# A change to a kernel

A Trainium2 kernel in raw Bass. Each change is traced through the code before it is run; then its result is given, and at the end why.

## The inputs

From the reference program:

~~~python
D_MODEL = 1024
BATCH = 1
SEQ = 512
DEPTH = 1
EPS = 1e-6
NEG = -1e30
A_HEADS = 8
A_KV_HEADS = 2
A_HEAD_DIM = 64
WINDOW = 128
BLOCK = 128
N_BUCKETS = 32
MAX_DISTANCE = 128
B_HEADS = 8
Q_LORA = 384
KV_LORA = 256
NOPE_DIM = 64
ROPE_DIM = 32
V_DIM = 64
ROPE_THETA = 10000.0
A_WIDTH = A_HEADS * A_HEAD_DIM
B_WIDTH = B_HEADS * V_DIM
MIX_WIDTH = A_WIDTH + B_WIDTH
IN_SPLITS = (A_WIDTH, A_KV_HEADS * A_HEAD_DIM, A_KV_HEADS * A_HEAD_DIM, Q_LORA, KV_LORA, ROPE_DIM)
IN_WIDTH = sum(IN_SPLITS)
N_EXPERTS = 16
EXPERT_FF = 1024
CAPACITY_FACTOR = 2
GRID_W = 64
CTX_LEN = 256
N_MIXERS = 2
A_HEADS_2 = 4
A_DK = 128
A_DV = 256
N_DIR = 2
CHUNK = 64
D_FF = 2816
A_PROJ = 2 * A_HEADS_2 * A_DK + A_HEADS_2 * A_DV + D_MODEL + 2 * N_DIR * A_HEADS_2
N_A = sum(1 for i in range(DEPTH) if i % N_MIXERS == 0)
N_B = DEPTH - N_A
_drawn_inputs = setup_inputs
def setup_inputs(seed=0):
    out = dict(first_inputs(seed))
    for name, value in second_inputs(seed + 1).items():
        if name != "x":
            out[name + "_2"] = value
    return out
def setup_inputs(seed=0):
    import zlib
    import numpy as np
    out = dict(_drawn_inputs(seed))
    spreads = {}
    factors = {'a_sink': 8.0,
     'b_mod_2': 3.183,
     'g_mix_2': 3.853,
     'g_ffn_2': 5.35,
     'a_head_gain_2': 8.0,
     'f_b_conv_2': 8.0}
    for name, (base, spread) in spreads.items():
        noise = np.random.default_rng([zlib.crc32(name.encode()), seed]).standard_normal(out[name].shape)
        drawn = base * np.exp(spread * noise) if base else spread * noise
        out[name] = __import__('jax').numpy.asarray(drawn.astype(out[name].dtype))
    for name, factor in factors.items():
        out[name] = (out[name] * factor).astype(out[name].dtype)
    return out
~~~

## The kernel

This version passes the check below. Parts that the changes do not touch are left out, as marked.

~~~python
from contextlib import ExitStack
import math
import numpy as np
import concourse.bass as bass
from concourse import mybir
F32 = mybir.dt.float32
F32R = mybir.dt.float32r
ALU = mybir.AluOpType
ACT = mybir.ActivationFunctionType
AX = mybir.AxisListType
P = 128
S = 512
D = 1024
NT = S // P
KD = D // P
HALF = 512
# ... lines 17 to 33 left out
SLOT = 2048
RINGN = 16
# ... lines 36 to 45 left out
SHARED = {
# ... lines 47 to 49 left out
    "pe_route": "pe_wo pe_h2T pe_lp pe_lg pe_affT pe_posT",
# ... lines 51 to 74 left out
    "act_ctx": "ssqc rscs xc hcT vc",
# ... lines 76 to 81 left out
class Marks:
# ... lines 83 to 90 left out
    def inc(self, name, key=0, by=1):
        shared = SEM_OF.get(name, name)
        self.count[shared] = self.count.get(shared, 0) + by
        self.here[name, key] = self.count[shared]
        return self.sem(name), by
    def at(self, name, key=0):
        return self.sem(name), self.value(name, key)
    def value(self, name, key):
        assert not self.known or (name, key) in self.known, (name, key)
# ... lines 100 to 123 left out
def program(nc, I, out, known):
# ... lines 125 to 129 left out
    with ctx:
        M = Marks(nc, ctx, known)
        inc, at = M.inc, M.at
        base = -(-nc.sbuf_base // 32) * 32
        SB = ctx.enter_context(nc.sbuf_tensor("sb", [P, WORDS], F32))
# ... lines 135 to 144 left out
        def sb(off, *shape):
            n = int(np.prod(shape))
            v = SB[:, off:off + n]
            if len(shape) == 2:
                return v.rearrange("p (a b) -> p a b", a=shape[0])
            if len(shape) == 3:
                return v.rearrange("p (a b c) -> p a b c", a=shape[0], b=shape[1])
            return v
        def view(v, *shape):
            return v.rearrange("p (a b) -> p a b", a=shape[0])
        def bank(b, n=HALF):
            return PS[:, b * HALF:b * HALF + n]
# ... lines 157 to 196 left out
        assert where[0] <= T16, where[0] - T16
        hot, outside, bvec = modrow[:, 0, :], modrow[:, 1, :], modrow[:, 2, :]
        w_in, w_in_lo, w_in_hi = (view(v[:, 0:KD * 1440], KD) for v in (RAW, R_LOW, R_MID))
        w_qb = sb(W_QB, 3, 768)
        w_kvb = sb(W_KVB, 2, 1024)
        w_o = view(place("raw_o", W_O, KD * D, F32)[:, :], KD)
        w_mod = [sb(o, 3072) for o in (0, 3072, 6144, W_O, W_O + 3072)]
        x_res = sb(XR, NT, D)
        xT_hi = [place(f"r_xhi{k}", T16 + k * S, S, F32R) for k in range(KD)]
        xT_lo = [place(f"r_xlo{k}", QKV + k * S, S, F32R) for k in range(KD)]
        junk = sb(QKV + 7168, D)
        zsq = sb(XR, NT, QKW)
        zqk = sb(Z, NT, QKW)
        zr = sb(Z + NT * QKW, NT, ZR)
        cqT = sb(Z, 5, S)
        qTa = sb(QKV, 4, S)
        kz = sb(QKV + 2048, 2, S)
        bias = sb(QKV + 4096, AH, 384)
        pA = sb(XR, 8, 384)
        ptA = sb(T16 + 2048, 4, 384)
        oT = view(place("x_ot", T16, KD * S, F32)[:, :], KD)
        wo_hi, wo_lo = view(R_LOW[:, 0:KD * D], KD), view(R_MID[:, 4096:4096 + KD * D], KD)
        oT_hi = [R_LOW[:, 8192 + k * S:8192 + (k + 1) * S] for k in range(4)] \
            + [place(f"r_oh{k}", o, S, F32R)[:, :] for k, o in enumerate((Z + 4096, Z + 4608, Z + 5120, SPARE))]
        oT_lo = [R_TOP[:, k * S:(k + 1) * S] for k in range(KD)]
        qb = sb(QKV, NT, 768)
        kb = sb(QKV + 3072, NT, 768)
        vb = sb(QKV + 6144, NT, 512)
        pB = [sb(o, S) for o in (SPARE, SPARE + S, SPARE + 2 * S, Z + 4096)]
        pT = [[sb(XR + 2048 * g + 1024 * e, NT, 256) for e in range(2)] for g in range(2)]
        sqB = [sb(XR + 2560, 1280), sb(XR + 1024, 1280)]
        rope_t = sb(XR, 4 * 128)
        qkT_hi, qkT_lo = ([[place(f"r_{part}{j}{h}", o + 1024 * n + 512 * j, S, F32R)[0:BW, :] for j in range(2)]
                           for h, o in enumerate((Z, Z + 2048, RING + 6 * SLOT, RING + 7 * SLOT))] for n, part in enumerate(("bh", "bl")))
        sqA = sb(9216, 2, 4, P)
        sumO = sb(10240, 2, S)
        sqG = sb(11264, 2, 256)
        rO = mxA[:, 0:8]
        h2 = sb(Z, NT, D)
        h2T = sb(QKV + 4096, 2, KD, P)
        g2row = sb(QKV + 6144, D)
        junk2 = sb(SPARE + 512, D)
        lpart = [sb(SPARE + 1536 + P * i, P) for i in range(2)]
        lsel = max8.rearrange("p a b -> p (a b)")
        wr_g = csil
        rows16 = sb(Z + 4096, 2, S)
        scan16, work = rows16[0:16, 0, :], rows16[0:16, 1, :]
        sel = sb(SPARE, S)[0:16, :]
# ... lines 245 to 250 stand in the diff
        h2lo = [place(f"r_h2lo{t}", Z + t * D, D, F32R) for t in range(NT)]
        xeT = sb(Z + 4096, 2, KD, CAP)
        YEHI, YE = QKV + 4096, QKV + 5120
        yehi = place("r_yehi", YEHI, D, F32R)
        yelo = place("r_yelo", YE, D, F32R)
        ye = sb(YE, D)
        xe = place("x_rows", YEHI, D, F32)
        actT = [sb(Z + 4096, 4, P), sb(Z + 5120, 4, P)]
        GT = place("r_gt", SPARE, S, F32R)
        sil = act = sb(SPARE + 512, S)
        onehot = view(place("r_onehot", SPARE + 1024, NT * P, F32R)[:, :], NT)
        MDX = MDV + 1
        vm = sb(12288, 6 * MH, MDX).rearrange("p (t h) c -> p t h c", h=MH)
        kTm = sb(18456, MH, S)
        qTm = sb(20504, MH, S)
        kr = sb(MODROW, MH, NT, MDK)
        krc = sb(SPARE, NCT, MH * MDK)
# ... lines 268 to 274 stand in the diff
        Mn_lo = place("r_mnl", QKV + 6656, S, F32R)[0:36, :]
        ident_r = place("r_id", QKV + 7680, 40, F32R)[0:36, :]
        refs = sb(QKV + 7936, 7, 36)[0:36, :, :]
        gates = sb(Z, 5, ALLN)
        osig = sb(Z, NT, D)
        xs = sb(T16, NT, D)
        ym = sb(T16, NT, D)
        decay = [sb(QKV + 4096, 2, S), sb(QKV, 2, S)]
        qs = [sb(QKV + 5120, 2, S), sb(QKV + 1024, 2, S)]
        kp = [sb(o, 2 * 5, MDK).rearrange("p (d t) c -> p d t c", d=2) for o in (Z + 4096, QKV + 2048)]
        def state_at(h, d, i):
            n = 4 * d + i
            if n == 7:
                return sb(SPARE + 1024 + MDX * (h % 2), MDX)
            return sb((22552, 8192)[h % 2] + MDX * n, MDX)
        ccol, floor = (v.rearrange("p (n d h) -> p n d h", n=NT, d=2) for v in (negA, sumA))
        smalls = st2.rearrange("p a t h -> p (a t h)")
        acol = smalls[:, 0:48].rearrange("p (t d h) -> p t d h", t=6, d=2)
        refcol = smalls[:, 48:80].rearrange("p (i d h) -> p i d h", i=4, d=2)
        gcolm = st.rearrange("p t c -> p (t c)")[:, 0:24].rearrange("p (i d h) -> p i d h", i=3, d=2)
        rM = mxA
        rsv = rs.rearrange("p (n h) -> p n h", h=MH)
        bmrow = sb(QKV + 7168, 2, HALF)
        GATE_AT = [(m // 4, m % 4, n) for n, m in enumerate((4, 5, 10, 11))]
        ga_b = sb(QKV, 2, D)
        gfin = sb(QKV + 2048, D)
        conv = view(CONV[:, :], 3, S)
        def b_unit(u):
            g, j = divmod(u, 4)
            return 2 * (g // 2) + j // 2, 2 * (g % 2) + j % 2
        def a_width(b):
            return (2 if b // 2 in (0, NT - 1) else 3) * P
        PROJ = [("k", 0), ("k", 1), ("q", 0), ("q", 1)] + [("v", j) for j in range(4)] + [("o", j) for j in range(4)]
        def p_raw(n):
            return RAW[:, n % 3 * 2048:(n % 3 + 1) * 2048]
        def p_lo(n):
            return R_LOW[:, n % 3 * 2048:(n % 3 + 1) * 2048]
        def p_hi(n):
            return R_LOW[:, 6144 + n % 3 * 2048:6144 + (n % 3 + 1) * 2048]
        def proj_end(n):
            kind, j = PROJ[n]
            if kind in "vo":
                return ("pe_" + kind, (j // 2, 5 if kind == "v" else 3)) if j % 2 else ("pe_" + kind + "h", j // 2)
            return {"k": ("pe_kc", (j, 1)), "q": ("pe_ql", 2 * j + 1)}[kind]
        hT_hi = [R_H[:, k * S:(k + 1) * S] for k in range(KD)]
        hT_lo, hT_x = ([place(f"r_h{n}{k}", T16 + k * S, S, dt)[:, :] for k in range(KD)] for n, dt in (("l", F32R), ("x", F32)))
# ... lines 321 to 361 left out
        bank_of = {}
        EXPERT_ORDER = [("g", 0), ("u", 0), ("g", 1), ("u", 1), ("y", 0), ("y", 1)]
        @block.tensor
        def _(pe):
# ... lines 366 to 403 left out
            for half in range(2):
# ... lines 405 to 407 left out
                for k in range(KD):
# ... lines 409 to 421 left out
                    for i in range(6):
                        t, c, kk = (i // 3, i % 3, k) if half == 0 else (2 + k // 4, (6 * (k % 4) + i) // 8, (6 * k + i) % 8)
                        if kk == 0:
                            nb(("z", t, c), ("z_a" if c == 1 else "z_d", (t, c)))
                        tok, col = slice(t * P, (t + 1) * P), slice(c * ZCH, (c + 1) * ZCH)
                        mm = split_product(bank(bank_of["z", t, c], ZCH), xT_hi[kk][:, tok], xT_lo[kk][:, tok],
                                           w_in_hi[:, kk, col], w_in_lo[:, kk, col], kk == 0, kk == KD - 1)
                        if kk == KD - 1:
# ... lines 430 to 470 left out
            for b in range(8):
# ... lines 472 to 478 left out
                for i in range(4):
                    x = nb(("At", b, i), ("ptA_" + "da"[i % 2], (b, i)), banks=5)
                    pe.wait_ge(*at("Ap", (b, i)))
                    for kk in range(nk):
                        tr = pe.transpose(bank(x)[:, kk * P:(kk + 1) * P], pA[:, 4 * (b % 2) + i, kk * P:(kk + 1) * P], ident)
                    tr.then_inc(*inc("pe_At", (b, i)))
                x = nb(("Ao", b), ("oTa", b), banks=5)
                for i0 in (0, 2):
                    for i in (i0, i0 + 1):
                        pe.wait_ge(*at("ptA_" + "da"[i % 2], (b, i)))
                    for kk in range(nk):
                        for i in (i0, i0 + 1):
                            o = PS[64 * (i % 2):64 * (i % 2) + 64, x * HALF + (i // 2) * P:x * HALF + (i // 2 + 1) * P]
                            mm = pe.matmul(o, zr[:, lo + kk, g * AD:(g + 1) * AD], ptA[:, i, kk * P:(kk + 1) * P],
                                           start=(kk == 0), stop=(kk == nk - 1), skip_group_check=True)
# ... lines 494 to 552 left out
            def b_values(g):
                x = fixed(7, ("Bo", g), ("oTb", g))
                for kk in range(NT):
                    for e in range(2):
                        if kk == 0:
                            pe.wait_ge(*at("ptB", 4 * g + 2 * e + 1))
                        h = 2 * (g // 2) + e
                        mm = pe.matmul(PS[64 * e:64 * e + 64, x * HALF:x * HALF + 256], vb[:, kk, h * VD:(h + 1) * VD],
                                       pT[g % 2][e][:, kk, :], start=(kk == 0), stop=(kk == NT - 1), skip_group_check=True)
                mm.then_inc(*inc("pe_Bo", g))
            def out_squares(i):
                x = fixed(7 if i else 4, ("on", i), ("rO1", i))
                pe.wait_ge(*(at("sumG", 7) if i else at("sumA", 3)))
                for t in range(NT):
                    mm = pe.matmul(bank(x)[:, t:t + 1], sumO[:, i, t * P:(t + 1) * P], ones[:, 0:1], start=True, stop=True)
                mm.then_inc(*inc("pe_on", i))
# ... lines 569 to 571 left out
            out_squares(0)
            for u in range(3):
                b_scores(u)
            for u in range(32):
                if u < 29:
                    b_scores(u + 3)
                x = fixed(3 + u % 2, ("Bt", u), ("ptB", u))
                pe.wait_ge(*at("Bp", u))
                for kk in range(NT):
                    tr = pe.transpose(bank(x)[:, kk * P:(kk + 1) * P], pB[u % 4][:, kk * P:(kk + 1) * P], ident)
                tr.then_inc(*inc("pe_Bt", u))
                if u == 24:
                    turn_mod()
                if u % 8 in (0, 3) and u < 24:
                    b_heads(u // 8 * 2 + u % 8 // 3 + 2)
                if u % 4 == 1 and u > 4:
                    b_values(u // 4 - 1)
            b_values(7)
            def out_product(t, part, hfs=(0, 1)):
                for hf in hfs:
                    x = nb(("wo", t, part, hf), ("x1", (t, part, hf)), banks=7)
                    tok, col = slice(t * P, (t + 1) * P), slice(hf * HALF, (hf + 1) * HALF)
                    for k in range(4 * part, 4 * part + 4):
                        if t == 0 and hf == 0:
                            pe.wait_ge(*at("wol", k))
                            pe.wait_ge(*at("oTl", k))
                        mm = split_product(bank(x), oT_hi[k][:, tok], oT_lo[k][:, tok], wo_hi[:, k, col], wo_lo[:, k, col],
                                           k == 4 * part, k == 4 * part + 3)
                    mm.then_inc(*inc("pe_wo", (t, part, hf)))
            def turn_context(ks):
                for tt in range(NCT):
                    pe.wait_ge(*at("xc", tt))
                for k in ks:
                    if k % 2 == 0:
                        x = nb(("hcT", k // 2), ("hcT", k + 1), banks=7)
                    for tt in range(NCT):
                        o = k % 2 * CTXN + tt * P
                        tr = pe.transpose(bank(x)[:, o:o + P], xc[tt][:, k * P:(k + 1) * P], ident)
                    if k % 2:
                        tr.then_inc(*inc("pe_hcT", k // 2))
            def turn_affinities():
                x2 = nb("affT", ("affT", 0), banks=7)
                pe.wait_ge(*at("aff"))
                for t in range(NT):
                    tr = pe.transpose(PS[0:16, x2 * HALF + t * P:x2 * HALF + (t + 1) * P], aff[:, t, :], ident)
                tr.then_inc(*inc("pe_affT"))
            def context_values():
                pe.wait_ge(*at("w_vc"))
                for k in range(KD):
                    pe.wait_ge(*at("hcT", k))
# ... lines 622 to 628 stand in the diff
                        if k == KD - 1:
                            mm.then_inc(*inc("pe_vc", tt))
            def turn_rows(t, khs=(0, 1)):
                for kh in khs:
                    x = nb(("h2T", t, kh), ("h2T_" + "ad"[kh], t), banks=7)
                    pe.wait_ge(*at("x1", (t, 1, kh)))
                    for k in range(4):
                        tr = pe.transpose(bank(x)[:, k * P:(k + 1) * P], x_res[:, t, (4 * kh + k) * P:(4 * kh + k + 1) * P], ident)
                    tr.then_inc(*inc("pe_h2T", (t, kh)))
            def logit_parts(t):
                pe.wait_ge(*at("h2T_d", t))
                pe.wait_ge(*at("h2T_a", t))
                o = nb(("lp", t), ("lpe", t), banks=7) * HALF
                for k in range(KD):
                    j = k % 4
                    mm = pe.matmul(PS[32 * j:32 * j + 32, o:o + P], wr_g[:, k, :], h2T[:, t % 2, k, :],
                                   start=(k < 4), stop=(k >= 4), skip_group_check=True)
                mm.then_inc(*inc("pe_lp", t))
            def logit_sums(t):
                pe.wait_ge(*at("lpe", t))
# ... lines 649 to 658 stand in the diff
            out_product(1, 1)
            turn_rows(0)
            out_product(2, 1)
            turn_rows(1)
            logit_parts(0)
            out_product(3, 1, (0,))
            turn_rows(2)
            logit_parts(1)
            logit_sums(0)
            out_product(3, 1, (1,))
            logit_parts(2)
            logit_sums(1)
            turn_rows(3)
            logit_sums(2)
            turn_context(range(4))
            logit_parts(3)
            turn_context((4, 5))
            logit_sums(3)
            turn_context((6, 7))
            turn_affinities()
            context_values()
            def run_on(b, count):
                for _ in range(count):
                    pe.matmul(bank(b), h2hi[0][:, 0:P], h2hi[0][:, 0:HALF], start=True, stop=True)
            pe.wait_ge(*at("h2hi", 0))
            x = nb("posT", ("posT", 0), banks=7)
            run_on(x, 6)
            pe.wait_ge(*at("pos"))
            for t in range(NT):
                tr = pe.transpose(bank(x)[:, t * 16:(t + 1) * 16], posr.bitcast(F32)[:, t * P:(t + 1) * P], ident[0:16, 0:16])
            tr.then_inc(*inc("pe_posT"))
            run_on(nb("idle", ("posT", 0), banks=7), 5)
            def gather(i):
                pe.wait_ge(*at("x_onehot", i))
                for hf in range(2):
                    claim(6 + hf, ("x_xe_" + "da"[hf], i))
                    for t in range(NT):
                        if i == 0:
                            pe.wait_ge(*at("h2hi", t))
                            pe.wait_ge(*at("h2lo", t))
                        for part in (h2hi, h2lo):
                            mm = pe.matmul(bank(6 + hf), onehot[:, t, :], part[t][:, hf * HALF:(hf + 1) * HALF],
                                           start=(t == 0 and part is h2hi), stop=(t == NT - 1 and part is h2lo))
                    mm.then_inc(*inc("x_pe_xe", (i, hf)))
                claim(5, ("x_gcol", i))
                for t in range(NT):
                    mm = pe.matmul(bank(5, 16), onehot[:, t, :].bitcast(F32), aff[:, t, :], start=(t == 0), stop=(t == NT - 1))
                mm.then_inc(*inc("x_pe_g", i))
            def turn_xe(i):
                pe.wait_ge(*at("x_xe_d", i))
                pe.wait_ge(*at("x_xe_a", i))
                for j in range(2):
                    claim(6 + j, ("x_xT_" + "da"[j], i))
                    for q in range(4):
                        tr = pe.transpose(bank(6 + j)[:, q * P:(q + 1) * P], xe[:, 512 * j + q:512 * (j + 1):4], ident)
                    tr.then_inc(*inc("x_pe_xT", (i, j)))
            def turn_act(i, e):
                claim(3, ("x_aT", (i, e)))
                pe.wait_ge(*at("x_act", (i, e)))
                for fb in range(4):
                    tr = pe.transpose(bank(3)[:, fb * P:(fb + 1) * P], act[:, fb:512:4], ident)
                tr.then_inc(*inc("x_pe_aT", (i, e)))
            def scatter(i, n):
                t, hf = divmod(n, 2)
                if n == 0:
                    pe.wait_ge(*at("x_GT", i))
                if n < 2:
                    pe.wait_ge(*at("x_yhi", (i, n)))
                    pe.wait_ge(*at("x_ylo", (i, n)))
                b = claim(scatter_bank(i, n), ("x_add", (i, n)))
                pe.matmul(bank(b), GT[:, t * P:(t + 1) * P], yehi[:, hf * HALF:(hf + 1) * HALF], start=True, stop=False)
                pe.matmul(bank(b), GT[:, t * P:(t + 1) * P], yelo[:, hf * HALF:(hf + 1) * HALF],
                          start=False, stop=True).then_inc(*inc("x_pe_sc", (i, n)))
            def weights(i, n, b, lhsT, adds=None):
                for ch in range(4):
                    c = 24 * i + 4 * n + ch
                    if c % 2 == 0:
                        pe.wait_ge(*at(f"w_slot{c % RINGN // 2}", c))
                    for kk in range(2):
                        k = 2 * ch + kk
                        if c == NCHUNK - 1:
# ... lines 740 to 746 stand in the diff
                        scatter(i - 1, adds + ch)
            def tokens(e):
                return lambda k: xeT[:, e, k, :]
            def hidden(e):
                return lambda k: actT[e][:, k % 4, CAP * (k // 4):CAP * (k // 4) + CAP]
            gather(0)
            turn_xe(0)
            for i in range(PAIRS):
                pe.wait_ge(*at("x_xT_d", i))
                pe.wait_ge(*at("x_xT_a", i))
                weights(i, 0, claim(0, ("x_sil", (i, 0))), tokens(0))
                weights(i, 1, claim(1, ("x_act", (i, 0))), tokens(0), adds=0)
                weights(i, 2, claim(2, ("x_sil", (i, 1))), tokens(1), adds=4)
                turn_act(i, 0)
                claim(4, ("x_GT", i))
                pe.wait_ge(*at("x_selcur", i))
                pe.matmul(bank(4), selcur, posr, start=True, stop=True).then_inc(*inc("x_pe_posb", i))
                weights(i, 3, claim(0, ("x_act", (i, 1))), tokens(1))
                if i + 1 < PAIRS:
                    gather(i + 1)
                pe.wait_ge(*at("x_aT", (i, 0)))
                weights(i, 4, claim(1, ("x_ye_a", (i, 0)), ("x_ye_d", (i, 0))), hidden(0))
                turn_act(i, 1)
                if i + 1 < PAIRS:
                    turn_xe(i + 1)
                pe.wait_ge(*at("x_aT", (i, 1)))
                weights(i, 5, claim(2, ("x_ye_a", (i, 1)), ("x_ye_d", (i, 1))), hidden(1))
            pe.wait_ge(*at("x_GT", PAIRS - 1))
            claim(3, ("x_aT", (PAIRS - 1, 1)))
            for _ in range(9):
                pe.matmul(bank(3), GT[:, 0:P], GT[:, :], start=True, stop=True)
            owner[3] = ()
            for n in range(8):
                scatter(PAIRS - 1, n)
            turn[0] = 0
            lat = hT_hi, hT_lo, S
            con = hcT_hi, hcT_lo, CTXN
            def gate_parts(hi, lo, n, name):
                x = nb("p" + name, ("gp" + name[1], 0))
                for n_, h in enumerate((hi, lo)):
                    for k in range(KD):
                        mm = pe.matmul(PS[0:32, x * HALF:x * HALF + n], wg_both[:, k, :], h[k],
                                       start=(n_ == 0 and k == 0), stop=(n_ == 1 and k == KD - 1))
                mm.then_inc(*inc("pe_p" + name))
            def gate_sums(n, name):
# ... lines 792 to 846 left out
            def m_columns():
# ... lines 848 to 851 left out
                for n, rows in enumerate(blocks):
                    tr = pe.transpose(bank(x)[:, n * 36:(n + 1) * 36], rows, ident[0:36, 0:36])
# ... lines 854 to 889 left out
            def wide_product(kind, j, tt, rows, t, parts):
# ... lines 891 to 893 left out
                hi, lo, c = rows[0], rows[1], slice(t * P, (t + 1) * P)
# ... lines 895 to 904 left out
            for m_, (kind, j) in enumerate(PROJ):
# ... lines 906 to 924 left out
                elif kind in "kq":
# ... lines 926 to 1062 left out
            for q, (kind, j) in enumerate(PIECES):
# ... lines 1064 to 1071 left out
                elif kind == "up":
# ... lines 1073 to 1080 left out
                elif j == 4:
# ... lines 1082 to 1100 left out
        def _(eng):
# ... lines 1102 to 1106 left out
            def rows(dst, r, name, n):
                eng.dma_start(dst[r:r + n, :], I[name].rearrange("a (r c) -> (a r) c", c=P)).then_inc(*inc("vec1_in", "last", 16))
            eng.dma_start(v1[C_LN1:C_LN1 + 8, :], I["ln1_g"].rearrange("a (r c) -> (a r) c", c=P)).then_inc(*inc("ln1_in", 0, 16))
            rows(v1, C_CQ, "cq_norm_g", 3)
            rows(v1, C_CKV, "ckv_norm_g", 2)
            rows(v1, C_OA, "out_a_g", 4)
            rows(v1, C_OB, "out_b_g", 4)
            rows(v1, C_GMIX, "g_mix_2", 8)
            rows(v1, C_GFFN, "g_ffn_2", 8)
            rows(v1, C_BMOD, "b_mod_2", 48)
            rows(v1, C_C, "c_2", 8)
# ... lines 1118 to 1318 left out
            def context_cols(ks):
                for k in ks:
                    eng.wait_ge(*at("pe_hcT", k // 2))
                    o = k % 2 * CTXN
                    act_(hcT[:, k, :], bank(bank_of["hcT", k // 2])[:, o:o + CTXN], ACT.Identity, scale=gsc[:, k:k + 1],
                         bias=mc[:, 1, k:k + 1]).then_inc(*inc("hcT", k))
            for t in range(NT):
# ... lines 1326 to 1345 left out
                if t == 0:
                    eng.wait_ge(*at("xc_in"))
                    for tt in range(NCT):
                        if tt:
                            eng.wait_ge(*at("ssqc", tt - 1))
                        act_(sb(SLOT_AT[7], D), xc[tt], ACT.Square, accum_out=ssq[:, 12 + tt:13 + tt]).then_inc(*inc("ssqc", tt))
# ... lines 1352 to 1362 left out
            for tt in range(NCT):
                eng.wait_ge(*at("pe_vc", tt))
                copy(vc[:, tt, :], bank(bank_of["vc", tt])).then_inc(*inc("vc", tt))
# ... lines 1366 to 1636 left out
        def _(eng):
# ... lines 1638 to 1838 left out
            mean_eps(rO[:, 0:4], bank(bank_of["on", 0], 4), HALF).then_inc(*inc("rO1", 0))
            def b_normalise(u):
                eng.wait_ge(*at("Be", u))
                ve.reciprocal(sumB[:, u:u + 1], sumB[:, u:u + 1]).then_inc(*inc("Brec", u))
                eng.wait_ge(*at("Brec", u))
                ve.tensor_scalar(pB[u % 4], pB[u % 4], sumB[:, u:u + 1], None, ALU.mult).then_inc(*inc("Bp", u))
            for u in range(3):
                b_max(u)
            b_normalise(0)
            for u in range(32):
                if u < 31:
                    b_normalise(u + 1)
                if u < 29:
                    b_max(u + 3)
                if u % 8 in (2, 5) and u < 24:
                    b_rest(u // 8 * 2 + u % 8 // 5 + 2)
                if u >= 16 and u % 4 == 0:
                    sum_b(u // 4 - 2)
                if u == 24:
                    mod_cols()
                if 9 <= u < 19 and u % 3 == 0:
                    wo_rest((u - 9) // 3)
                if u in (10, 13, 16, 19):
                    o_rest((u - 10) // 3)
            sum_b(6)
            sum_b(7)
            for k in range(4, KD):
                wo_rest(k)
                o_rest(k)
            eng.wait_ge(*at("pe_on", 1))
            mean_eps(rO[:, 4:8], bank(7, 4), HALF).then_inc(*inc("rO1", 1))
            eng.wait_ge(*at("rO2"))
            ve.reciprocal(rO, rO).then_inc(*inc("rO3"))
            eng.wait_ge(*at("rO3"))
            ve.tensor_reduce(lsel, ident.rearrange("p (j c) -> p c j", j=4)[:, 0:16, :], AX.X, ALU.add).then_inc(*inc("lsel"))
            eng.wait_ge(*at("x_again"))
            eng.wait_ge(*at("g2_in"))
            def rows_evac(t):
                eng.wait_ge(*at("pe_h2T", (t, 1)))
                if t >= 2:
                    eng.wait_ge(*at("pe_lp", t - 2))
                ve.tensor_copy(h2T[:, t % 2, 4:8, :], bank(bank_of["h2T", t, 1]).rearrange("p (k q) -> p k q", k=4)).then_inc(*inc("h2T_d", t))
            def h2_rest(t):
                eng.wait_ge(*at("h2hi", t))
                ve.tensor_tensor(h2lo[t][:, :], h2[:, t, :], h2hi[t][:, :].bitcast(F32), ALU.subtract).then_inc(*inc("h2lo", t))
            def x1_add(t, part, hf):
                o = x_res[:, t, hf * HALF:(hf + 1) * HALF]
                if part:
                    eng.wait_ge(*at("x1", (t, 0, hf)))
# ... lines 1888 to 1895 stand in the diff
                if t == 1:
                    eng.wait_ge(*at("ssqc", NCT - 1))
                    mean_eps(rs[:, 12:14], ssq[:, 12:14], D).then_inc(*inc("rsce"))
                for hf in range(2):
                    x1_add(t, 1, hf)
                    if hf == 0:
                        eng.wait_ge(*at("ssq2", (t, 0)))
                        mean_eps(rs[:, c], ssq[:, 4 + 2 * t:5 + 2 * t], D).then_inc(*inc("rs2h", t))
                        if t == NT - 1:
                            rows_evac(2)
                            h2_rest(2)
                if t in (1, 2):
                    rows_evac(t - 1)
                if t == 1:
                    eng.wait_ge(*at("rscs"))
                    ve.reciprocal(rs[:, 12:14], rs[:, 12:14]).then_inc(*inc("rsc"))
                eng.wait_ge(*at("rs2h", t))
                eng.wait_ge(*at("ssq2", (t, 1)))
                ve.scalar_tensor_tensor(rs[:, c], ssq[:, 5 + 2 * t:6 + 2 * t], 1.0 / D, rs[:, c], ALU.mult, ALU.add).then_inc(*inc("rs2e", t))
                if t == NT - 1:
                    rows_evac(3)
                eng.wait_ge(*at("rs2s", t))
                ve.reciprocal(rs[:, c], rs[:, c]).then_inc(*inc("rs2", t))
                eng.wait_ge(*at("rs2", t))
                for hf in range(2):
                    s_ = slice(hf * HALF, (hf + 1) * HALF)
                    ve.scalar_tensor_tensor(h2[:, t, s_], x_res[:, t, s_], rs[:, c], g2row[:, s_], ALU.mult, ALU.mult).then_inc(*inc("h2", (t, hf)))
                if t in (1, 2):
                    h2_rest(t - 1)
            eng.wait_ge(*at("pe_lg", 3))
            lgt = bank(7, 64).rearrange("p (t e) -> p t e", t=NT)
            ve.tensor_tensor(tmp64, lgt, rs[:, 4:8].unsqueeze(2).broadcast_to([P, NT, 16]), ALU.mult).then_inc(*inc("lgw"))
            eng.wait_ge(*at("lgw"))
            ve.tensor_reduce(sm4[:, 0:4], tmp64, AX.X, ALU.max).then_inc(*inc("lgx"))
            eng.wait_ge(*at("lgx"))
            ve.tensor_tensor(tmp64, tmp64, sm4[:, 0:4].unsqueeze(2).broadcast_to([P, NT, 16]), ALU.subtract).then_inc(*inc("lgm"))
            eng.wait_ge(*at("lge"))
            ve.tensor_reduce(sm4[:, 4:8], tmp64, AX.X, ALU.add).then_inc(*inc("lgs"))
            eng.wait_ge(*at("lgs"))
            ve.reciprocal(sm4[:, 4:8], sm4[:, 4:8]).then_inc(*inc("lgr"))
            eng.wait_ge(*at("lgr"))
            ve.tensor_tensor(aff, tmp64, sm4[:, 4:8].unsqueeze(2).broadcast_to([P, NT, 16]), ALU.mult).then_inc(*inc("aff"))
            eng.wait_ge(*at("affT"))
            for r in range(CAP // 8):
                if r:
                    eng.wait_ge(*at("topk", 2 * r - 1))
# ... lines 1942 to 2092 left out
                ve.tensor_tensor_scan(TM, CC, CC, 0.0, ALU.max, ALU.max).then_inc(*inc("mm"))
                eng.wait_ge(*at("mm"))
                ve.tensor_tensor(BC, BC, TM, ALU.add).then_inc(*inc("bm"))
            def m_rows():
# ... lines 2097 to 2113 left out
                ve.tensor_copy(gates[bwd, 1, 0:S], gates[bwd, 4, CTXN:ALLN][:, ::-1]).then_inc(*inc("cn", "rows"))
                eng.wait_ge(*at("cn", "rows"))
# ... lines 2116 to 2336 left out
        def _(eng):
# ... lines 2338 to 2340 left out
            def rows(dst, r, name, n):
                eng.dma_start(dst[r:r + n, :], I[name].rearrange("a (r c) -> (a r) c", c=P)).then_inc(*inc("vec_in", "last", 16))
            eng.dma_start(v2[C_CONV:C_CONV + 66, :], I["f_w_conv_2"].rearrange("a k (r c) -> (a k r) c", c=P)).then_inc(*inc("vec_in", "last", 16))
            rows(v2, C_BCONV, "f_b_conv_2", NF)
            rows(v2, C_HG, "a_head_gain_2", 8)
            rows(v2, C_LN2, "ln2_g", 8)
# ... lines 2347 to 2368 left out
            eng.wait_ge(*at("hcT", KD - 1))
            eng.dma_start(hc_dram, hcT.rearrange("p k q -> p (k q)")).then_inc(*inc("hc_out", 0, 16))
            eng.wait_ge(*at("vc", NCT - 1))
            eng.dma_start(vc_dram, vc.rearrange("p t f -> p (t f)")).then_inc(*inc("vc_out", 0, 16))
# ... lines 2373 to 2417 left out
                eng.wait_ge(*at("ym", 12 + t))
                a = eng.tensor_tensor(v, v, osig[:, t, 3 * MDV:4 * MDV], ALU.mult)
            a.then_inc(*inc("yo"))
            for a in range(2):
                cols = slice(256 * a, 256 * a + 256)
                for k in range(0, KD, 2):
                    eng.wait_ge(*at("hh", (a, k)))
                    eng.tensor_tensor(hF_lo[k][:, cols], hF_x[k][:, cols], hF_hi[k][:, cols].bitcast(F32), ALU.subtract).then_inc(*inc("hl", (a, k)))
            for f in range(NF):
                eng.wait_ge(*at("gh", f))
                eng.tensor_tensor(g_lo(f), conv[:, f % 3, :], g_hi(f).bitcast(F32), ALU.subtract).then_inc(*inc("gl_lo", f))
        @block.sync
        def _(sp):
            sp.dma_start(SB[:, PERS:PERS + P + CAP + 1 + 128], I["const_a"]).then_inc(*inc("const_in", 0, 16))
            xv = I["x"].rearrange("a (t p) d -> p (a t) d", p=P)
            for t in range(NT):
                sp.dma_start(x_res[:, t, :], xv[:, t, :]).then_inc(*inc(f"x_in{t}", 0, 16))
            wv = I["w_in"].rearrange("a (k p) n -> p (a k) n", p=P)
            for j in range(5):
                k = slice(W_PART[j], W_PART[j + 1])
                sp.dma_start(w_in[:, k, :], wv[:, k, :]).then_inc(*inc(f"w_in{j}", 0, 16))
                if j == 1:
                    sp.dma_start(modrow[0:32, 0:2, :].rearrange("p a b -> p (a b)"), I["const_b"][0:32, :]).then_inc(*inc("hot_in", 0, 16))
                    sp.dma_start(relb[0:32, :], I["rel_bias"]).then_inc(*inc("relb_in", 0, 16))
            sp.wait_ge(*at("bvec_out"))
            sp.dma_start(bias, bass.AP(bvec_dram.tensor, P - 1, [[S - 1, P], [P * S, AH], [1, 384]])).then_inc(*inc("bias_in", 0, 16))
            wm = I["w_mod_2"].rearrange("a (k p) n -> p (a k) n", p=P)
            sp.wait_ge(*at("pe_z", (3, 2)))
            for m in range(16):
                if m == 14:
                    sp.dma_start(w_qb, I["w_qb"].rearrange("a (k p) n -> p (a k) n", p=P)).then_inc(*inc("w_qb", 0, 16))
                    sp.dma_start(w_kvb, I["w_kvb"].rearrange("a (k p) n -> p (a k) n", p=P)).then_inc(*inc("w_kvb", 0, 16))
                    sp.dma_start(wr, I["w_router"].rearrange("a (k p) n -> p (a k) n", p=P)).then_inc(*inc("wr_in", 0, 16))
                if m >= 5:
                    sp.wait_ge(*at("pe_mod", m - 5))
                sp.dma_start(w_mod[m % 5], wm[:, m // 2, (m % 2) * 3072:(m % 2 + 1) * 3072]).then_inc(*inc(f"w_mod{m % 5}", m, 16))
            sp.wait_ge(*at("pe_mod", 14))
            sp.dma_start(w_o, I["w_o"].rearrange("a (k p) n -> p (a k) n", p=P)).then_inc(*inc("w_o", 0, 16))
            experts = [I[n].rearrange("a e (c p j) f -> (a e) c p (j f)", p=P, j=4) for n in ("w_gate", "w_up", "w_down")]
            def expert_load(c, halves=None):
                kind, e = EXPERT_ORDER[c % 24 // 4]
                s = c % RINGN
                rows = experts["guy".index(kind)][c // 24 * 2 + e, c % 4 // 2]
                if RINGN <= c < 2 * RINGN or c == NCHUNK - 2:
                    for i in range(2):
                        sp.wait_ge(*at("x_used", c + i - RINGN))
                        if c == NCHUNK - 2 and i == 1:
                            for kk in range(2):
                                sp.dma_start(sb(RING_AT[s + 1] + kk * D, D), rows[:, SLOT + kk * D:SLOT + (kk + 1) * D]).then_inc(*inc(f"w_last{kk}", 0, 16))
                        else:
                            sp.dma_start(sb(RING_AT[s + i], SLOT), rows[:, i * SLOT:(i + 1) * SLOT]).then_inc(*inc(f"w_slot{s // 2}", c, 16))
# ... lines 2469 to 2475 stand in the diff
                        sp.dma_start(sb(RING_AT[s + i], SLOT), rows[:, i * SLOT:(i + 1) * SLOT]).then_inc(*inc(f"w_slot{s // 2}", c, 16))
            sp.wait_ge(*at("pe_Bo", 7))
            sp.dma_start(x_res, xv).then_inc(*inc("x_again", 0, 16))
            sp.dma_start(g2row, I["ln2_g"].broadcast_to([P, D])).then_inc(*inc("g2_in", 0, 16))
            for r, j4, i in GATE_AT:
                sp.dma_start(bmrow[32 * j4:32 * j4 + 1, r - 1, :], I["b_mod_2"][:, (4 * r + j4) * HALF:(4 * r + j4 + 1) * HALF]).then_inc(*inc("bmod_in", 0, 16))
            sp.wait_ge(*at("pe_on", 1))
            expert_load(10, (1,))
# ... lines 2484 to 2502 stand in the diff
            expert_load(4)
            sp.wait_ge(*at("pe_hcT", KD // 2 - 1))
            expert_load(12, (0,))
            sp.wait_ge(*at("pe_vc", "half"))
            expert_load(6, (0,))
            sp.wait_ge(*at("pe_vc", NCT - 1))
            expert_load(6, (1,))
            sp.wait_ge(*at("hc_out"))
            expert_load(12, (1,))
            for c in range(RINGN, NCHUNK, 2):
                expert_load(c)
            ow = I["a_w_out_2"].rearrange("a (k p) n -> p (a k) n", p=P)
            uw = I["f_w_up_2"].rearrange("a (k p) n -> p (a k) n", p=P)
            freed = {8: proj_end(11), 9: ("pe_w2", (0, 3)), 10: ("pe_w2", (1, 3))}
            for q in range(3, len(PIECES)):
                freed[8 + q] = piece_end(q - 3)
            def piece(n):
                dst = view(w_raw(n - 8), KD)
                if n in freed:
                    sp.wait_ge(*at(*freed[n]))
                if PIECES[n - 8][0] == "up":
                    lo = PIECES[n - 8][1] * 256
                    sp.dma_start(dst[:, :, 0:256], uw[:, :, lo:lo + 256]).then_inc(*inc(f"big{n % 3}", n, 16))
                    sp.dma_start(dst[:, :, 256:512], uw[:, :, FF + lo:FF + lo + 256]).then_inc(*inc(f"big{n % 3}", n, 16))
                else:
                    f0 = 4 * PIECES[n - 8][1]
                    nf = min(4, NF - f0)
                    sp.dma_start(view(w_raw(n - 8), 4)[:, 0:nf, :], dwn[:, f0:f0 + nf, :]).then_inc(*inc(f"big{n % 3}", n, 16))
            dwn = I["f_w_down_2"].rearrange("a (f p) n -> p (a f) n", p=P)
            for n, (kind, j) in enumerate(PROJ):
                sp.wait_ge(*(at(*proj_end(n - 3)) if n >= 3 else at("x_used", NCHUNK - 10 + n)))
                if n == 3:
                    for t in range(NCT):
                        sp.dma_start(vm[:, t, 0:2, 0:MDV], vc_dram[:, t * HALF:(t + 1) * HALF].rearrange("p (h c) -> p h c", h=2)).then_inc(*inc("vc_in", 0, 16))
                if kind in "kq":
                    lo = {"k": 512, "q": 0}[kind] + 256 * j
                    rows = view(p_raw(n), KD), aw[:, :, lo:lo + 256]
                else:
                    lo = {"v": 1024, "o": 2048}[kind] + HALF * (j // 2)
                    rows = view(p_raw(n), 4), aw[:, j % 2 * 4:j % 2 * 4 + 4, lo:lo + HALF]
                sp.dma_start(*rows).then_inc(*inc(f"proj{n % 3}", n, 16))
                if n == 1:
                    sp.wait_ge(*at("x_used", NCHUNK - 5))
                    for i in range(2):
                        sp.dma_start(hc_half[i][:, :], hc_dram[:, 4 * CTXN * i:4 * CTXN * (i + 1)]).then_inc(*inc("hc_in", 0, 16))
            sp.wait_ge(*at(*proj_end(11)))
# ... lines 2549 to 2585 left out
~~~

## The check

Each version is built for the chip and then run in the instruction-level simulator with its race detector on. The run must end, and the outputs must be finite and agree with the reference within bounds. A version can fail by a data race, a semaphore race, a deadlock, NaN or inf, wrong values, a read of memory that it has not written, or a refusal by the build. The simulator fills memory that was never written with NaN and refuses most reads of bytes that still belong to an earlier tile. The race detector takes semaphore waits and drains, with what follows from them, as order. Queue order serves between TensorE's matmuls and transposes, except in the row-tile case below; on another engine it does not order a compute instruction's write after an earlier compute instruction's read, whatever the distance. It also counts as data races, when nothing orders them, two engines on one PSUM bank and 32-partition quadrant, reads included; two matmuls from different row tiles of one tiling mode into one bank and quadrant; and two Pool instructions in which different Q7 cores both read or both write the same 16 partitions, the cores being counted from each operand's start partition. A wait on an engine's compute instruction covers its earlier compute instructions. Most reads of SBUF or PSUM bytes last written under another tensor's name are refused, padding included.

## Change 1, to the kernel above

~~~diff
--- before.py
+++ after.py
@@ -245,6 +245,16 @@
         SLOT_AT = [RING + SLOT * n for n in range(12)] + [T16, T16 + SLOT]
         RING_AT = SLOT_AT[10:14] + [MODROW, QKV + 6144] + SLOT_AT[0:10]
         ring = [sb(o, 2, D) for o in RING_AT]
+        FIRST_BY_COLS = (0, 6, 8, 14)
+        def first_cols(s):
+            pair = s - s % 2
+            assert RING_AT[pair + 1] == RING_AT[pair] + SLOT
+            return sb(RING_AT[pair], 4, D)[:, :, s % 2 * HALF:(s % 2 + 1) * HALF]
+        def expert_cols(c, kk, hf):
+            s = c % RINGN
+            if c < RINGN and s - s % 2 in FIRST_BY_COLS:
+                return first_cols(s)[:, 2 * kk + hf, :]
+            return ring[s][:, kk, hf * HALF:(hf + 1) * HALF]
         posr = place("r_posr", TABS, S, F32R)[0:16, :]
         selcur = place("r_selcur", SELCUR, P, F32R)[0:16, :]
         h2hi = [place(f"r_h2hi{t}", QKV + t * D, D, F32R) for t in range(NT)]
@@ -268,7 +278,7 @@
         xc = [sb(SLOT_AT[6], D), sb(SLOT_AT[6] + D, D)]
         hcT = sb(SLOT_AT[7], KD, CTXN)
         vc = sb(YE, NCT, HALF)
-        w_vc = sb(SLOT_AT[0], KD, HALF)
+        w_vc = [first_cols(6 + i) for i in range(2)]
         xn = sb(12288, NT, D)
         Mn = sb(QKV + 7168, S)[0:36, :]
         Mn_hi = place("r_mnh", QKV + 6144, S, F32R)[0:36, :]
@@ -622,7 +632,7 @@
                     for tt in range(NCT):
                         if k == 0:
                             nb(("vc", tt), ("vc", tt), banks=7)
-                        mm = pe.matmul(bank(bank_of["vc", tt]), hcT[:, k, tt * P:(tt + 1) * P], w_vc[:, k, :],
+                        mm = pe.matmul(bank(bank_of["vc", tt]), hcT[:, k, tt * P:(tt + 1) * P], w_vc[k // 4][:, k % 4, :],
                                        start=(k == 0), stop=(k == KD - 1))
                         if k == KD // 2 - 1 and tt == NCT - 1:
                             mm.then_inc(*inc("pe_vc", "half"))
@@ -649,10 +659,11 @@
                 o = 7 * HALF + 16 * t
                 pe.matmul(PS[:, o:o + 16], lpart[t % 2], lsel, start=True, stop=True).then_inc(*inc("pe_lg", t))
             pe.wait_ge(*at("wr_g"))
-            for t in range(NT):
-                out_product(t, 0)
-                if t == 0:
-                    out_squares(1)
+            for hf in range(2):
+                for t in range(NT):
+                    out_product(t, 0, (hf,))
+                    if (hf, t) == (0, 1):
+                        out_squares(1)
             claim(7, ("lgw", 0))
             pe.wait_ge(*at("lsel"))
             out_product(0, 1)
@@ -740,7 +751,7 @@
                             pe.wait_ge(*at(f"w_last{kk}"))
                         for hf in range(2):
                             mm = pe.matmul(PS[64 * hf:64 * hf + 64, b * HALF:(b + 1) * HALF], lhsT(k),
-                                           ring[c % RINGN][:, kk, hf * HALF:(hf + 1) * HALF],
+                                           expert_cols(c, kk, hf),
                                            start=(k == 0), stop=(k == KD - 1), skip_group_check=True)
                     mm.then_inc(*inc("x_used", c))
                     if adds is not None and i:
@@ -1888,8 +1899,8 @@
                 eng.wait_ge(*at("pe_wo", (t, part, hf)))
                 ve.scalar_tensor_tensor(o, bank(bank_of["wo", t, part, hf]), rO[:, 4 * part + t:4 * part + t + 1], o,
                                         ALU.mult, ALU.add).then_inc(*inc("x1", (t, part, hf)))
-            for t in range(NT):
-                for hf in range(2):
+            for hf in range(2):
+                for t in range(NT):
                     x1_add(t, 0, hf)
             for t in range(NT):
                 c = slice(4 + t, 5 + t)
@@ -2469,7 +2480,10 @@
                     return
                 if c >= RINGN:
                     sp.wait_ge(*at("x_used", c + 1 - RINGN))
-                if halves is None and RING_AT[s + 1] == RING_AT[s] + SLOT:
+                if c < RINGN and s in FIRST_BY_COLS:
+                    for i in halves or (0, 1):
+                        sp.dma_start(first_cols(s + i), rows[:, i * SLOT:(i + 1) * SLOT].rearrange("p (a b) -> p a b", a=4)).then_inc(*inc(f"w_slot{s // 2}", c, 16))
+                elif halves is None and RING_AT[s + 1] == RING_AT[s] + SLOT:
                     sp.dma_start(sb(RING_AT[s], 2 * SLOT), rows).then_inc(*inc(f"w_slot{s // 2}", c, 16))
                 else:
                     for i in halves or (0, 1):
@@ -2484,19 +2498,21 @@
             for t in range(NCT):
                 sp.dma_start(xc[t], I["ctx_2"][0, t * P:(t + 1) * P, :]).then_inc(*inc("xc_in", 0, 16))
             aw = I["a_w_in_2"].rearrange("a (k p) n -> p (a k) n", p=P)
-            sp.wait_ge(*at("pe_wo", (3, 0, 1)))
-            sp.dma_start(w_vc, aw[:, :, 1024:1024 + HALF]).then_inc(*inc("w_vc", 0, 16))
+            for i in range(2):
+                sp.wait_ge(*at("pe_wo", (3, 0, i)))
+                sp.dma_start(w_vc[i], aw[:, 4 * i:4 * i + 4, 1024:1024 + HALF]).then_inc(*inc("w_vc", 0, 16))
+                expert_load(14, (i,))
             sp.dma_start(wg, I["a_w_in_2"].rearrange("a (k p) n -> p (a k) n", p=P)[:, :, 3072:3088]).then_inc(*inc("wg_in", 0, 16))
-            expert_load(14)
             expert_load(10, (0,))
             expert_load(2, (0,))
             sp.wait_ge(*at("gate_row"))
             for r, j4, i in GATE_AT:
                 sp.dma_start(gate_dram[i // 2:i // 2 + 1, (i % 2) * HALF:(i % 2 + 1) * HALF], modrow[32 * j4:32 * j4 + 1, r, :]).then_inc(*inc("gate_out", 0, 16))
-            sp.wait_ge(*at("pe_wo", (3, 1, 1)))
-            expert_load(0)
+            for i in range(2):
+                sp.wait_ge(*at("pe_wo", (3, 1, i)))
+                expert_load(0, (i,))
+                expert_load(8, (i,))
             expert_load(2, (1,))
-            expert_load(8)
             sp.wait_ge(*at("gate_out"))
             sp.wait_ge(*at("pe_lp", NT - 1))
             sp.wait_ge(*at("h2", (NT - 1, 1)))
~~~

### Trace

**Step 1. Inventory, in diff order.**
- `FIRST_BY_COLS`, `first_cols`, `expert_cols`: for chunks c < 16 in ring pairs 0, 6, 8 and 14, a chunk becomes a column half of the 4096-word pair instead of one 2048-word slot.
- `w_vc`: one [P, 8, 512] view becomes two [P, 4, 512] views, `first_cols(6)` and `first_cols(7)`.
- `context_values`: the rhs is now `w_vc[k // 4][:, k % 4, :]`.
- PE part-0 output products: the loop becomes hf outside, t inside, and `out_squares(1)` moves to after (0, 1).
- `weights`: the rhs is read through `expert_cols`.
- Vector part-0 `x1_add`: the same loop exchange.
- `expert_load`: a column branch for c < 16 in the four pairs, with one DMA per half on `w_slot{s // 2}`.
- SP order: `w_vc`, chunks 14/15, 0/1 and 8/9 are loaded by halves, behind `pe_wo (3, 0, i)` and `pe_wo (3, 1, i)`.

**Step 2. The addresses.** `RING_AT = SLOT_AT[10:14] + [MODROW, QKV + 6144] + SLOT_AT[0:10]`. Ring 0, 1 are SLOT_AT 10, 11; ring 6, 7 are SLOT_AT 0, 1; ring 8, 9 are SLOT_AT 2, 3; ring 14, 15 are SLOT_AT 8, 9. Every pair is 2048 words apart, so the assert in `first_cols` holds. The view is 4 rows of 1024 words, and chunk s takes columns 0:512 (even) or 512:1024 (odd) of all four rows.

**Step 3. Does the reader pick the words that the load wrote?** The load views `rows[:, i * SLOT:(i + 1) * SLOT]` as a=4, b=512, so flat word kk·1024 + hf·512 + b sits at a = 2kk + hf. The reader takes `first_cols(s)[:, 2 * kk + hf, :]`. For c=1, kk=1, hf=0 both give a=2, columns 512:1024. They agree. Shapes on both sides of the DMA are [P, 4, 512].

**Step 4. Are the semaphore values still right?** `expert_load(14, (0,))` and `(1,)` each add 16 to `w_slot7` under key 14, and the mark keeps the later count, so the wait at c=14 asks for both. `w_vc` likewise reaches 32 under key 0, and `pe.wait_ge(*at("w_vc"))` takes the final mark. The full sum means that both DMAs have landed. Whether `w_vc` shares a semaphore lies in left-out lines of `SHARED`.

**Step 5. Output products.** PE order is now (0..3, hf 0), then (0..3, hf 1); Vector's `x1_add(t, 0, hf)` runs in the same order, so bank evacuation follows production and no cycle shows. The `wol` and `oTl` waits under `t == 0 and hf == 0` still come on the first product. `out_squares(1)` still comes after two products, and its bank 7 lies outside the `banks=7` rotation.

**Step 6. Does a half load overwrite `w_o` columns still in use?** `wo_hi` is `R_LOW[:, 0:KD * D]` with rows of 1024, so a column half of its rows serves only one hf. After `pe_wo (3, 0, 0)` every part-0, hf-0 product is complete, since matmuls complete in program order. For part 1 the products of t = 0..2 precede `out_product(3, 1, (0,))`, so `pe_wo (3, 1, 0)` covers all of hf 0. The exact bases of `R_LOW` and `R_MID` are left out; if they coincide with the ring as the order suggests, the halves are free when written.

**Step 7. Chunks 6/7 over `w_vc`.** `expert_load(6, (0,))` waits for `pe_vc "half"`, set at k = 3 and the last tt. It writes `first_cols(6)`, exactly `w_vc[0]`, read for k = 0..3. `expert_load(6, (1,))` writes `w_vc[1]` after `pe_vc NCT - 1`. Both are closed by those waits.

**Step 8. Who writes the pairs next?** The first reload is `for c in range(RINGN, NCHUNK, 2): expert_load(c)` with c=16, s=0. The unchanged branch is `if RINGN <= c < 2 * RINGN or c == NCHUNK - 2:`, with `sp.wait_ge(*at("x_used", c + i - RINGN))` and a DMA into `sb(RING_AT[s + i], SLOT)`.

For i=0 SP waits for `x_used` of chunk 0, then writes RING_AT[0] words 0..2047, which are rows a=0 and a=1 of the pair, all 1024 columns. Under the new layout chunk 1 keeps its a=0 half at words 512..1023 and its a=1 half at words 1536..2047 of that same range. Does anything make the DMA wait for chunk 1?

**Step 9. Following it.** PE runs chunk 0's four matmuls, then `mm.then_inc(*inc("x_used", c))` with c=0, one increment. Chunk 1 follows: at kk=0 it reads `first_cols(1)[:, 0, :]` and `[:, 1, :]`, words 512..1023 and 1536..2047 from RING_AT[0]. Its own increment comes only after those reads and is key 1.

SP's wait for key 0 is met before them. SP's earlier waits are `pe_hcT`, `pe_vc`, `hc_out` and the output-product marks; all concern work before chunk 0, and none covers chunk 1. The wait for key 1 is issued only at i=1, after the first DMA has gone out. So the write of RING_AT[0] and chunk 1's reads have no order.

In the old layout chunk 1 lived wholly in RING_AT[1], which that second wait protected.

**Step 10. Other trips.** c=22 (pair 6) waits for `x_used` 6 and overwrites rows a=0, 1 of chunk 7. c=24 does the same to chunk 9, and c=30 to chunk 15. A middle trip outside the list, c=18, has chunk 2 whole in RING_AT[2], so its per-slot wait is enough. From c=32 on, the chunks being replaced (16 up) use the slot layout again. The i=1 half is fine: by then the odd chunk is done, and the even one before it.

**Step 11. Weighing.** The loads, the reader's indexing and the loop exchange hold. The reload of the first ring turn keeps a per-slot wait while each slot now holds half of two chunks. The DMA into RING_AT[0] at c=16 is ordered after chunk 0 only and collides with chunk 1's weight reads; no printed wait separates them, and the overlap exists on every schedule as an unordered pair. Wrong values could follow if the data landed early, but the race detector should meet the unordered accesses first. The forecast is a data race.

Verdict before the run: it fails with a data race (chance of passing: 4 in 100).

### Result

The version failed with a data race.

~~~text
RaceCondition: Single-core race (core 0)
WRITE(sb) without proper synchronization with prior op READ(sb) which is PE instruction #1410, but this WRITE is only synchronized with PE instructions through #1409. The current op is SDMA packets on HWDGE queue of SP (qSPDynamicHW) engines 0,1,2,3,4,5,6,7,8,9,10,11,12,13,14,15 (#64 on engine 0).
Prior Instruction I-2125 :  PE Matmult out=[dt.float32@ps_set:[[4096, 64], [1, 512]]] in=[dt.float32@sb_set+20992:[[53190, 128], [1, 512]], dt.float32@sb_set+41600:[[53190, 128], [1, 64]]] start_tensor_calc=False stop_tensor_calc=False tile_size=(128, 64) tile_position=(0, 0) 
Current Instruction I-11182 :  SP DMACopy wait:S[pe_moe]>=6 out=[dt.float32@sb_set+20480:[[53190, 128], [1, 2048]]] in=[dt.float32@in_w_down_set:[[4096, 128], [1, 2048]]] queue=qSPDynamicHW mode=Copy oob_is_err=True cce_op=AluOpType.bypass single_packet=False ant_dge_precooked=True  update:S[w_slot0]+=16
~~~

## Trying a fix

Steps 8 and 9 found this. The write at 20480, waiting `pe_moe` 6, is c=16, i=0; the read at 20992, 512 words on, is PE #1410, chunk 1. Both reload halves need the odd chunk's mark in all four `FIRST_BY_COLS` pairs, step 10's trips included.

~~~diff
--- before.py
+++ after.py
@@ -2472,5 +2472,5 @@
                 if RINGN <= c < 2 * RINGN or c == NCHUNK - 2:
                     for i in range(2):
-                        sp.wait_ge(*at("x_used", c + i - RINGN))
+                        sp.wait_ge(*at("x_used", c + (1 if c < 2 * RINGN and s in FIRST_BY_COLS else i) - RINGN))
                         if c == NCHUNK - 2 and i == 1:
                             for kk in range(2):
~~~

For c = 16, 22, 24 and 30 both DMAs now follow `x_used` of the odd chunk, whose increment comes after both chunks' reads. PE needs no reloaded chunk to reach that mark, so no cycle appears. Counts, addresses and the final c = NCHUNK - 2 path stay unchanged. The remaining risk is a later fault that the race hid, chiefly in the left-out bases behind the early half loads; the likely layout agrees with them. Chance of passing: 90 in 100.

The patched version passed the check.

The run confirms the wait on the odd chunk and finds no cycle or later fault in the simulator; the patched version was not run on a chip. The patch cures the fault and keeps the column layout. It gives up the overlap of the first reload DMA of each such pair with the odd chunk's matmuls. The forecast's layout of the early half loads is a guess at left-out lines, stated as likely.

## Why change 1 failed

A wait covers only the reads ordered before the increment it counts, so a write must be ordered after the reads of every chunk whose words it touches; one wait on the last of those chunks is enough here, since PE's matmuls complete in program order. The code and the race detector's message carry this. Before the change each slot held one chunk, and `sp.wait_ge(*at("x_used", c + i - RINGN))` named that chunk. The Trainium skill's overview calls unsynchronised access to the same memory a real hazard, so wrong values on a chip are possible.

The trace in hindsight. Steps 8 and 9 decided it, and both hold in what they say of chunk 1's words.

Step 9 has one incomplete list: "SP's earlier waits are `pe_hcT`, `pe_vc`, `hc_out` and the output-product marks". The printed queue also waits on `gate_row`, `gate_out`, `pe_lp` and `h2`, among others; none covers chunk 1, so the finding stands.

Step 6 rested on left-out bases of `R_LOW` and `R_MID`, and step 4 on left-out `SHARED` lines. The patched version keeps those loads and the loop exchange and passes, so the simulator found no fault in either. The reloads at c=22, 24 and 30, named in step 10, get their wait from the same patched line.

To carry over. When a change lets two ring chunks share the slots of a pair, check each later reload of those slots: the waits before it must together cover every chunk whose words the write touches, including the turn where the old layout is replaced by the next one.
